# A change to a kernel

A Trainium2 kernel in raw Bass. Each change is traced through the code before it is run; then its result is given, and at the end why.

## The inputs

From the reference program:

~~~python
D_MODEL = 1024
BATCH = 1
SEQ = 512
DEPTH = 1
MEM_LEN = 256
MIX_WIDTH = D_MODEL
GDN_HEADS = 4
GDN_HEAD_DIM = 128
GDN_WIDTH = GDN_HEADS * GDN_HEAD_DIM
CFM_WIDTH = MIX_WIDTH - GDN_WIDTH
GDN_SHORT_CONV = 4
CHUNK = 64
CFM_KERNEL = 31
XATTN_HEADS = 4
XATTN_HEAD_DIM = D_MODEL // XATTN_HEADS
D_FF = 2816
FFN_CONV = 3
EPS = 1e-6
IN_COLS = 4 * GDN_WIDTH + 2 * GDN_HEADS + 2 * CFM_WIDTH
DEPTH_2 = 2
N_A_LAYERS = DEPTH_2 // 2
N_B_LAYERS = DEPTH_2 - N_A_LAYERS
RET_HEADS = 4
RET_QK_DIM = 256
RET_V_DIM = 512
RET_WIDTH = RET_HEADS * RET_V_DIM
RET_QK_WIDTH = RET_HEADS * RET_QK_DIM
RET_CHUNK = 128
ROPE_BASE = 10000.0
SB_HEADS = 8
SB_QK_DIM = 128
SB_V_DIM = 256
SB_QK_WIDTH = SB_HEADS * SB_QK_DIM
SB_WIDTH = SB_HEADS * SB_V_DIM
SB_BLOCK = 128
_drawn_inputs = setup_inputs
def setup_inputs(seed=0):
    out = dict(first_inputs(seed))
    for name, value in second_inputs(seed + 1).items():
        if name != "x":
            out[name + "_2"] = value
    return out
def setup_inputs(seed=0):
    import zlib
    import numpy as np
    out = dict(_drawn_inputs(seed))
    spreads = {}
    factors = {'cfm_ln_b': 3.114,
     'ffn_conv_b': 2.749,
     'ret_norm_post_2': 5.823,
     'kv_norm_2': 6.609,
     'sb_norm_pre_2': 6.175,
     'sb_norm_post_2': 6.991}
    for name, (base, spread) in spreads.items():
        noise = np.random.default_rng([zlib.crc32(name.encode()), seed]).standard_normal(out[name].shape)
        drawn = base * np.exp(spread * noise) if base else spread * noise
        out[name] = __import__('jax').numpy.asarray(drawn.astype(out[name].dtype))
    for name, factor in factors.items():
        out[name] = (out[name] * factor).astype(out[name].dtype)
    return out
~~~

## The kernel

This version passes the check below. Parts that the changes do not touch are left out, as marked.

~~~python
from contextlib import ExitStack
import numpy as np
import concourse.bass as bass
from concourse import mybir
F32 = mybir.dt.float32
F32R = mybir.dt.float32r
ALU = mybir.AluOpType
ACT = mybir.ActivationFunctionType
AXX = mybir.AxisListType.X
T = 512
NB = 4
EPS = 1e-6
# ... lines 13 to 38 left out
    def wait_ge(self, sem, value):
        if self.had.get(sem.name, 0) < value:
            self.had[sem.name] = value
            self.e.wait_ge(sem, value)
class Dry:
    def __init__(self):
        self.n = 0
    def wait_ge(self, *a, **k):
        return self
    def then_inc(self, *a, **k):
        return self
    matmul = transpose = activation = tensor_tensor = tensor_scalar = scalar_tensor_tensor = wait_ge
    tensor_copy = tensor_reduce = reciprocal = bn_stats = bn_aggr = memset = dma_start = wait_ge
# ... lines 52 to 54 left out
        self.both = first, last
# ... lines 56 to 111 left out
def program(nc, A, out):
    root = ExitStack()
    with root:
# ... lines 115 to 133 left out
        RC = alloc(root, "rc", [128, 16])
# ... lines 135 to 149 left out
        with ExitStack() as ph:
# ... lines 151 to 163 left out
            SMV = alloc(ph, "smv", [128, 160])
# ... lines 165 to 225 left out
        ab = SMV[:, 0:32].rearrange("p (b c) -> p b c", c=8)
        def sv(i, n=16):
            return SMV[:, 32 + i * 16:32 + i * 16 + n]
        def sv3(i):
            return sv(i).rearrange("p (b h) -> p b h", h=4)
# ... lines 231 to 260 left out
        def by_head(i, p):
            return sv3(i)[:, :, 2 * p:2 * p + 2].rearrange("p b h -> p h b")
# ... lines 263 to 278 left out
        wabh, wabl, lgt, lgp, dcv, dca = (
            sig(n) for n in ("wab_hi", "wab_lo", "logit_sbuf", "logit_ps", "decay_vec", "decay_act"))
        vtp, vts = sig("v_tok_ps"), sig("v_tok")
        gmm, gdv, gac, ggp = (sig(n) for n in ("gdn_ps", "gdn_vec", "gdn_act", "gdn_pool"))
# ... lines 283 to 293 left out
        signals = [d_prm, d_prs, xsum, d_cst, d_wab, d_mem, d_cm, d_ch, d_cs, d_dd, d_sb, *d_x, *d_h, *d_w, hi, lo, used, xh, xl,
                   x2h, x2l, sq, sa, cs, ms, pw, dg, rw, rb, hs, zero, hvp, yr, cv, cva, wabh, wabl, lgt, lgp, dcv, dca, vtp, vts,
                   gmm, gdv, gac, ggp, memh, meml, memq, mems, glv, gla, tpd, tpa, tpp, kmv, vma, gtv, gta, lnv, lna, lnp,
# ... lines 297 to 346 left out
        def tensor_program(e):
# ... lines 348 to 362 left out
            def beat():
                bg.tick()
                fg.tick()
                side.tick()
# ... lines 367 to 476 left out
            t.then_inc(*lgp("ab"))
# ... lines 478 to 481 left out
            def logits():
# ... lines 483 to 487 left out
                rel[7] = [(dcv, "ab")]
                yield
            def decay():
                yield
                pe.wait_ge(*dcv["g"])
# ... lines 493 to 495 left out
                one(b[:, 16:32], BLK, sv(1), False, True).then_inc(*gmm("cum"))
                rel[6] = [(dcv, "cum")]
                yield
                b = bank(6)
                pe.wait_ge(*dcv["cum"])
                e.transpose(b[0:16, 0:128], sv(3), IDN[:]).then_inc(*gmm("g16"))
                rel[6] = [(dcv, "g16")]
                yield
                for p in range(2):
                    for h in range(2):
                        b = bank(6 + h)
                        pe.wait_ge(*dcv["g16"])
# ... lines 508 to 511 left out
                        t.then_inc(*gmm(("grow", p, h)))
                        rel[6 + h] = [(dcv, ("diff", p, h)), (dca, ("ea", p, h))]
                    yield
                yield
            def chain(p):
# ... lines 517 to 525 left out
                t.then_inc(*gmm((p, "kk")))
# ... lines 527 to 534 left out
                t.then_inc(*gmm((p, "cs")))
# ... lines 536 to 551 left out
                t.then_inc(*gmm((p, "qk")))
# ... lines 553 to 559 left out
                t.then_inc(*gmm((p, "tl")))
                rel[A_] = [(gac, (p, "tl", 0))]
                yield
                for n_ in range(5):
# ... lines 564 to 570 left out
                    t.then_inc(*gmm((p, "lt", n_)))
# ... lines 572 to 580 left out
                    t.then_inc(*gmm((p, "tt", n_)))
                    rel[B_] = [(gdv, (p, "tt", n_ + 1))]
                    if n_ < 4:
# ... lines 584 to 588 left out
                        t.then_inc(*gmm((p, "tx", n_)))
                        rel[A_] = [(gac, (p, "tl", n_ + 1))]
                    yield
                for h in range(2):
# ... lines 593 to 596 left out
                    t.then_inc(*gmm((p, "keys", h)))
                    rel[KBANK[p][h]] = [(gdv, (p, "keys", h))]
                yield
                for h in range(2):
# ... lines 601 to 609 left out
                    t.then_inc(*gmm((p, "u", h)))
                    rel[KBANK[p][h]] = [(gac, (p, "u", h))]
                yield
                for par in range(2):
# ... lines 614 to 621 left out
                    t.then_inc(*gmm((p, "w", par)))
# ... lines 623 to 626 left out
                for n in range(8):
# ... lines 628 to 634 left out
                    t.then_inc(*gmm((p, "ws", n)))
# ... lines 636 to 641 left out
                    if n < 7:
# ... lines 643 to 646 left out
                        t.then_inc(*gmm((p, "kv", n)))
# ... lines 648 to 652 left out
                    t.then_inc(*gmm((p, "o", n)))
# ... lines 654 to 1084 left out
        def scalar_program(e):
# ... lines 1086 to 1088 left out
            def beat(n=1):
                for _ in range(n):
                    bg.tick()
                    fg.tick()
                    side.tick()
                    gp.tick()
            def ahead(n):
                while st["hi"] < min(n, NS):
                    j = st["hi"]
                    ac.wait_ge(*d_w[j % NRAW][j])
                    if j >= NSPL:
                        ac.wait_ge(*used[j - NSPL])
                    e.activation(SH[j % NSPL][:], RAW[j % NRAW][:], ACT.Copy).then_inc(*hi(j))
                    st["hi"] += 1
            def square(key, dst, src, *after):
                for w in after:
                    ac.wait_ge(*w)
                e.activation(dst, src, ACT.Square).then_inc(*sq(key))
            def y_square(b, k, src, *after):
                if k == 0 and b > 1:
                    ac.wait_ge(*rw[("h", b - 1)])
                if k == 3:
                    ac.wait_ge(*sa[("y", b, 1)])
                square(("y", b, k), SQ[(k - 1) % 2][:] if k else SA[:], src, *after)
            def y_half_square(b, k, hf, src, *after):
                if hf:
                    ac.wait_ge(*(sa[("y", b, k)] if k < 7 and b < 5 else cs[("y", b, 0)]))
                else:
                    ac.wait_ge(*sa[("y", b, 3 if k < 6 else 2)])
                square(("y", b, k, hf), half(SQ, k % 4), src, *after)
            def y_rstd(b, hf):
                ac.wait_ge(*zero["eps"])
                ac.wait_ge(*cs[("y", b, hf)])
                if b > 1:
                    ac.wait_ge(*yv[("y", b - 1, "n", 7, 1)])
                e.activation(YR[:, TH[hf]], PS[7][:, TH[hf]], ACT.Ln, scale=1.0 / 1024, bias=EPB[:]).then_inc(
                    *yr((b, hf, "ln")))
                ac.wait_ge(*yr[(b, hf, "ln")])
                e.activation(YR[:, TH[hf]], YR[:, TH[hf]], ACT.Exp, scale=-0.5).then_inc(*yr((b, hf)))
            def h_square(b, k, hf):
                if hf:
                    ac.wait_ge(*(sa if k in H_PAIR[b] else cs)[("h", b, k, 0)])
                ac.wait_ge(*hv[(b, k, hf)])
                square(("h", b, k, hf), hsq(k), H[:, k, TH[hf]])
            def tile_hi(b, k, hf, g, dst, s, key, free):
                ac.wait_ge(*hv[(b, k, hf)])
                ac.wait_ge(*free)
                e.activation(dst[:, k, TH[hf]], H[:, k, TH[hf]], ACT.Copy, scale=prm(g[0], g[1] + k)).then_inc(
                    *s((key, k, hf)))
            ac.wait_ge(*d_prm["prm"])
            e.preload_act_table_set("natural_log_exp_and_others")
            for k in range(8):
                ac.wait_ge(*d_x[k][k])
                e.activation(XH[:, k, :], xt(k), ACT.Copy, scale=prm("norm_g", k)).then_inc(*xh(("x", k)))
                for n in {0: (1,), 1: (2,), 3: (3,), 7: (4,)}.get(k, ()):
                    ahead(n)
                square(("x", k), xsq(k), xt(k))
            ac.wait_ge(*d_wab["wab"])
            e.activation(WABH[:], WAB, ACT.Copy).then_inc(*wabh(0))
            ac.wait_ge(*zero["eps"])
            ac.wait_ge(*cs["x"])
            e.activation(RB[:], PS[7][:], ACT.Ln, scale=1.0 / 1024, bias=EPB[:]).then_inc(*yr(("x", "ln")))
            ac.wait_ge(*yr[("x", "ln")])
            e.activation(RB[:], RB[:], ACT.Exp, scale=-0.5).then_inc(*yr("x"))
            ac.wait_ge(*d_prs["prs"])
            def conv_act(n):
                p, i = n // 6, n % 6
                tile = (i // 2) * 4 + 2 * p + i % 2
                dst = QKS[p][:, i, :] if i < 4 else hd(R2[p], i - 4)
                ac.wait_ge(*cv[(n, 3)])
                if p == 0:
                    ac.wait_ge(*xl[("x", 7)])
                e.activation(dst, CA[n % 2][:], ACT.Silu).then_inc(*cva(tile))
            def decay():
                yield
                ac.wait_ge(*dcv["cum"])
                e.activation(sv(5), sv(3), ACT.Exp).then_inc(*dca("eg"))
                ac.wait_ge(*dcv["rest"])
                e.activation(sv(7), sv(7), ACT.Exp).then_inc(*dca("ekd"))
                yield
# ... lines 1169 to 1175 stand in the diff
                    yield
                relu_exp(1)
                yield
            def relu_exp(p):
                ac.wait_ge(*dcv[("diff", p, 1)])
                e.activation(UA[p], UA[p], ACT.Relu, scale=-1.0).then_inc(*dca(("relu", p)))
                ac.wait_ge(*dca[("relu", p)])
                e.activation(UA[p], UA[p], ACT.Exp, scale=-1.0).then_inc(*dca(("dec", p)))
            def chain(p):
                QK = QKS[p]
                yield
                for h in range(2):
                    ac.wait_ge(*cva[2 * p + h])
                    e.activation(hd(R1[p], h), QK[:, h, :], ACT.Square).then_inc(*gac((p, "sq", h)))
                yield
                for _ in range(4):
                    yield
                ac.wait_ge(*gmm[(p, "tl")])
                e.activation(UT[p], PS[KBANK[p][0]][:], ACT.Copy).then_inc(*gac((p, "tl", 0)))
                yield
                for n_ in range(5):
                    yield
                    if n_ < 4:
                        ac.wait_ge(*gmm[(p, "tx", n_)])
                        e.activation(UT[p], PS[KBANK[p][0]][:], ACT.Copy).then_inc(*gac((p, "tl", n_ + 1)))
                    yield
                yield
                for h in range(2):
                    ac.wait_ge(*gmm[(p, "u", h)])
                    e.activation(hd(R3[p], h), PS[KBANK[p][h]][:], ACT.Copy).then_inc(*gac((p, "u", h)))
                yield
                for par in range(2):
                    ac.wait_ge(*gmm[(p, "w", par)])
                    dst = R1[p].rearrange("p (g q c) -> p g q c", q=2, c=64)[:, :, par, :]
                    e.activation(dst, g3(PS[KBANK[p][par]][:]), ACT.Copy).then_inc(*gac((p, "w", par)))
                yield
                for _ in range(16):
                    yield
                for h in range(2):
                    ac.wait_ge(*gmm[(p, "o", 7)])
                    e.activation(QK[:, h, :], PS[6 + h][:], ACT.Copy).then_inc(*gac((p, "ot", h)))
            def mem():
                for k in range(8):
                    ac.wait_ge(*d_mem["mem"])
                    e.activation(MXH[:, k, :], mt(k), ACT.Copy, scale=prm("mem_g", k)).then_inc(*memh(("m", k)))
                    if k > 2:
                        ac.wait_ge(*mems[k - 2])
                    e.activation(MSQR[k % 2] if k else MSUM[:], mt(k), ACT.Square).then_inc(*memq(k))
                    yield
                for _ in range(3):
                    yield
            tmps = [KQ[:, 2, :], KQ[:, 3, :]]
            def taps_gp(c):
                for j in range(31):
                    w = prm("cw", c * 31 + j)
                    src = CP[:, c, 2 + j:2 + j + T]
                    ac.wait_ge(*glv[(c, "glu")])
                    if j == 0:
                        e.activation(ACC[:, c, :], src, ACT.Identity, scale=w, bias=prm("cb", c)).then_inc(*tpa((c, 0)))
                    else:
                        if j >= 3:
                            ac.wait_ge(*tpp[(c, j - 2)])
                        elif c == ON_GP[1]:
                            ac.wait_ge(*tpp[(ON_GP[0], 28 + j)])
                        if "switch" in gpb:
                            ac.wait_ge(*cva[11])
                        gpb[("tmp", c, j)], gpb["last"] = tmps[j % 2], (c, j)
                        e.activation(tmps[j % 2], src, ACT.Copy, scale=w).then_inc(*tpa((c, j)))
                    yield
            gpb.pop("switch", 0)
            ahead(7)
# ... lines 1247 to 1261 stand in the diff
            beat(3)
            ahead(10)
            bg.add(chain(0))
            def glu(c, j):
                beat(3)
                ahead(j + 5)
                if c == 0:
                    conv_act(4)
                    conv_act(5)
                ac.wait_ge(*glv[(c, "sg")])
                e.activation(VF[:], VF[:], ACT.Sigmoid).then_inc(*gla(c))
                beat(3)
                ahead(j + 6)
                if c in ON_GP:
                    gp.add(taps_gp(c))
            glu(0, 6)
            side.add(mem())
            glu(1, 8)
            for n in range(6, 12):
                beat(3)
                ahead(9 + n)
                conv_act(n)
                if n == 10:
                    fg.add(chain(1))
            gpb["switch"] = gpb["last"]
            tmps[:] = [CA[0][:], CA[1][:]]
            glu(2, 16)
            glu(3, 18)
            def cfm_norm():
                for _ in range(6):
                    yield
                for c in range(4):
                    ac.wait_ge(*lnv[("xc", c)])
                    if c < 2:
                        ac.wait_ge(*onp[(1, "cs")])
                    e.activation(CSQ[c][:], ACC[:, c, :], ACT.Square).then_inc(*lnq(c))
                for _ in range(8):
                    yield
            def cfm_tail(c):
                ac.wait_ge(*lnv[("sc", c)])
                e.activation(ACC[:, c, :], ACC[:, c, :], ACT.Silu, bias=prm("lb", c)).then_inc(*lna(c))
                ac.wait_ge(*lna[c])
                ac.wait_ge(*used[39])
                e.activation(X2H[:, 4 + c, :], ACC[:, c, :], ACT.Copy).then_inc(*x2h(("2mix", 4 + c)))
            def gdn_out(p):
                if p:
                    yield
                if p:
                    ac.wait_ge(*onp[(0, "cs")])
                for h in range(2):
                    ac.wait_ge(*gac[(p, "ot", h)])
                    e.activation(SQ[h][:], QKS[p][:, h, :], ACT.Square).then_inc(*onq((p, h)))
                for _ in range(4):
                    yield
            def head_hi(k):
                ac.wait_ge(*onv[(k // 2, "fin", k % 2)])
                e.activation(X2H[:, k, :], GT[:, k, :], ACT.Copy).then_inc(*x2h(("2mix", k)))
            def mem_v(cg, j):
                for tb in range(2):
                    ac.wait_ge(*used[j + 3 if tb else (j + 3, 0)])
                    ac.wait_ge(*onv[(0, "fin", 1)])
                    ac.wait_ge(*pw["mem"])
                    e.activation(VM[:, tb, cg * 512:cg * 512 + 512], PS[2 * cg + tb][:],
                                 ACT.Copy, scale=LNC[:, 2 + tb:3 + tb]).then_inc(*vma((cg, tb)))
            bg.drain()
            side.drain()
            for i, (kind, n) in enumerate(KEYS_GATES):
                if i == 5:
                    side.add(gdn_out(0))
                if kind == "mk":
                    beat()
                    gp.tick()
                    ahead(25 + i)
                else:
                    beat(3)
                    ahead(25 + i)
                    ac.wait_ge(*gtv[n])
                    e.activation(GT[:, n, :], GT[:, n, :], ACT.Silu).then_inc(*gta(n))
            gp.drain()
            fg.drain()
# ... lines 1342 to 1363 left out
            def y_first(y, b, m, j, bk, src_used=None):
                ac.wait_ge(*used[j])
                if b:
                    y_square(b, m, PS[bk][:])
                e.activation(Y[:, m, :], PS[bk][:], ACT.Copy).then_inc(*ya((y, m)))
# ... lines 1369 to 1411 left out
            def attend(h):
# ... lines 1413 to 1415 left out
                for u in range(2):
# ... lines 1417 to 1419 left out
                    for v in range(2):
                        tb = 2 * u + v
                        e.activation(Pm[:, tb, :], PS[4 + u][:, v * 256:v * 256 + 256], ACT.Exp, scale=1.0 / 16,
# ... lines 1423 to 1520 left out
            for h in range(4):
# ... lines 1522 to 1534 left out
                for tb in range(NB):
# ... lines 1536 to 1538 left out
                    e.activation(VH[:, tb, :], PS[RVB[h][tb]][:], ACT.Copy, scale=RC[:, tb:tb + 1]).then_inc(*rta(("v", h, tb)))
# ... lines 1540 to 1546 left out
                for tb in range(NB):
# ... lines 1548 to 1550 left out
                    e.activation(GR[:, tb, :], PS[tb][:], ACT.Silu, scale=RC[:, tb:tb + 1]).then_inc(*rta(("g", h, tb)))
# ... lines 1552 to 1572 left out
            def weights(p, h):
# ... lines 1574 to 1598 left out
                e.activation(F, F, ACT.Exp, scale=-1.0).then_inc(*sta(("exp", p, h)))
# ... lines 1600 to 1607 left out
                for s in range(NB):
                    n, o = (4 - s) * 128, SOFF[s]
                    ac.wait_ge(*stv[("c", p, h, s)])
                    e.activation(ZHS[h][:, o:o + n], ZZ[:, o:o + n], ACT.Exp)
                    e.activation(ZZ[:, o:o + n], ZZ[:, o:o + n], ACT.Exp).then_inc(*sta(("w", p, h, s)))
# ... lines 1613 to 1641 left out
            for p in range(4):
# ... lines 1643 to 1651 left out
                        beat(2)
                        ahead(j + i + 5)
                    while flow["z"] < 2 * p:
                        bg.tick()
                bg.drain()
                for part in (weights, values):
                    for h in range(2):
                        bg.add(part(p, h))
                j += 4
                if p:
                    flow["hold"] = True
                    sout(p - 1)
                    flow["hold"] = False
                    j += 4
                for part in ("gv" if p == 3 else "vg"):
                    for i in range(4):
                        if part == "g" or i < 3:
                            beat(2)
                            ahead(j + i + 5)
                        if part == "g":
                            ac.wait_ge(*stv[("g", p, i)])
                            e.activation(GS[:, i, :], GS[:, i, :], ACT.Silu).then_inc(*sta(("g", p, i)))
                            flow["g"].add((p, i))
                    if part == "v":
                        for tb in range(NB):
                            ac.wait_ge(*used[j + 3 if tb == 3 else (j + 3, tb)])
                            if p:
                                ac.wait_ge(*stm[("o", p - 1, 1, 1)])
                            e.activation(VH[:, tb, :], PS[SVB[p][tb]][:], ACT.Copy,
                                         scale=RC[:, tb:tb + 1]).then_inc(*sta(("v", p, tb)))
                            if tb % 2:
                                beat()
                        ahead(j + (8 if p == 3 else 9))
                        flow["v"].add(p)
                    j += 4
            while len(bg.todo) > 1:
                bg.tick()
            sout(3)
            boundary(5, j, 0, [], 2)
        def vector_program(e):
            ve = Lane(e)
            bg, fg, side, tp = Side(), Side(), Side(), Side()
            st = {"lo": 0}
            def beat(n=1, taps=1):
                for _ in range(n):
                    bg.tick()
                    fg.tick()
                    side.tick()
                    tp.ticks(taps)
            def low(n):
                while st["lo"] < min(n, NS):
                    j = st["lo"]
                    ve.wait_ge(*hi[j])
                    e.tensor_tensor(SL[j % NSPL][:], RAW[j % NRAW][:], SH[j % NSPL][:].bitcast(F32),
                                    ALU.subtract).then_inc(*lo(j))
                    st["lo"] += 1
            def diag(dst, n, col):
                return e.tensor_tensor(dst.rearrange("p (a b) -> p a b", b=128), bm(IDN[:], n), bc(col, 128), ALU.mult)
            def mean_sq(key, n=NB):
                ve.wait_ge(*cs[(*key, h_heads(key[1])[-1], 1)])
                e.tensor_scalar(MSQ[:, 0:n], PS[4][:, 0:n], 1.0 / 1024, EPS, ALU.mult, ALU.add).then_inc(*ms(key))
            def rstd_diag(key):
                ve.wait_ge(*pw[key])
                diag(DG[:], NB, RC[:, 0:NB]).then_inc(*dg(key))
            def row_copy(key):
                ve.wait_ge(*rw[key])
                e.tensor_copy(RB[:], PS[HRB[key[1]]][:]).then_inc(*rb(key))
            ve.wait_ge(*d_prm["prm"])
            for k in range(8):
                ve.wait_ge(*xh[("x", k)])
                e.scalar_tensor_tensor(XL[:, k, :], xt(k), prm("norm_g", k), XH[:, k, :].bitcast(F32), ALU.mult,
                                       ALU.subtract).then_inc(*xl(("x", k)))
                if k:
                    ve.wait_ge(*sq[("x", k)])
                    if k > 1:
                        ve.wait_ge(*xsum[k - 1])
                    e.tensor_tensor(xsq(0), xsq(0), xsq(k), ALU.add).then_inc(*xsum(k))
                for n in {0: (1,), 1: (2,), 3: (3,), 7: (4,)}.get(k, ()):
                    low(n)
            ve.wait_ge(*wabh[0])
# ... lines 1732 to 1738 stand in the diff
                ve.wait_ge(*used[j])
                ve.wait_ge(*yr["x"])
                ve.wait_ge(*(cv[(n - 1, 3)] if n else zero["pad"]))
                e.tensor_tensor(PAD[:, 4:4 + T], PS[bk][:], RB[:], ALU.mult).then_inc(*cv((n, 0)))
                ve.wait_ge(*cv[(n, 0)])
                if n >= 2:
                    q, i2 = (n - 2) // 6, (n - 2) % 6
                    ve.wait_ge(*cva[(i2 // 2) * 4 + 2 * q + i2 % 2])
# ... lines 1747 to 1752 stand in the diff
            def decay():
                yield
                ve.wait_ge(*gmm["cum"])
                e.tensor_copy(SMV[:, 80:112], PS[6][:, 0:32]).then_inc(*dcv("cum"))
                ve.wait_ge(*dcv["cum"])
                e.tensor_tensor(sv(7), sv(4), sv(3), ALU.subtract).then_inc(*dcv("rest"))
                yield
                ve.wait_ge(*gmm["g16"])
                e.tensor_copy(G16, PS[6][0:16, 0:128]).then_inc(*dcv("g16"))
                yield
                for p in range(2):
                    for h in range(2):
                        ve.wait_ge(*gmm[("grow", p, h)])
                        b = PS[6 + h]
                        for par in range(2):
                            R = RR[par]
                            t = e.tensor_tensor(g3(UA[p][R, h * 256:h * 256 + 256]),
                                                b[R, :].rearrange("p (b q c) -> p b q c", q=2, c=64)[:, :, par, :],
                                                bc(sv3(3)[:, :, 2 * p + h][R], 64), ALU.subtract)
                            if par:
                                t.then_inc(*dcv(("diff", p, h)))
                    yield
                yield
            def chain(p):
                QK = QKS[p]
                A_, B_ = (PS[i] for i in KBANK[p])
                yield
                ve.wait_ge(*gmm[(p, "kk")])
                ve.wait_ge(*d_ch["ch"])
                KD = hd(R3[p], 0)
                e.tensor_tensor(g3(KD), g3(B_[:]), bm(csh["id64"], 8), ALU.mult).then_inc(*gdv((p, "kd")))
                ve.wait_ge(*gdv[(p, "kd")])
                e.tensor_reduce(smp(p, MSQK), g3(KD), AXX, ALU.add).then_inc(*gdv((p, "kn")))
                ve.wait_ge(*gdv[(p, "kn")])
                e.tensor_scalar(smp(p, MSQK), smp(p, MSQK), 1.0, EPS, ALU.mult, ALU.add).then_inc(*gdv((p, "msk")))
                yield
                yield
                ve.wait_ge(*gmm[(p, "cs")])
                e.tensor_scalar(smp(p, MSQK + 1), A_[:, 0:8], 1.0, EPS, ALU.mult, ALU.add).then_inc(*gdv((p, "msq")))
# ... lines 1792 to 1798 stand in the diff
                e.tensor_tensor(hb(smp(p, FK)), hb(smp(p, FJ)), by_head(7, p), ALU.mult).then_inc(*gdv((p, "fk")))
                yield
                for h in range(2):
                    ve.wait_ge(*vtp[(p, h)])
                    ve.wait_ge(*ggp[(p, "nk")])
                    e.tensor_tensor(h3(R1[p], h), A_[:].rearrange("p (b c) -> p b c", c=128),
                                    bc(smp(p, NK)[:, 4 * h:4 * h + 4], 128), ALU.mult).then_inc(*vts((p, h)))
                    if h == 0:
                        yield
                ve.wait_ge(*gmm[(p, "kk")])
                ve.wait_ge(*ggp[(p, "ul")])
                e.tensor_tensor(UL[p], UL[p], B_[:], ALU.mult).then_inc(*gdv((p, "lt")))
                ve.wait_ge(*d_ch["ch"])
                ve.wait_ge(*gdv[(p, "lt")])
                e.scalar_tensor_tensor(g3(UTT[p]), g3(UL[p]), -1.0, bm(csh["m1t"], 8), ALU.mult, ALU.mult).then_inc(
                    *gdv((p, "tta")))
                ve.wait_ge(*gdv[(p, "tta")])
                e.tensor_tensor(g3(UTT[p]), g3(UTT[p]), bm(csh["id64"], 8), ALU.add).then_inc(*gdv((p, "tt", 0)))
                yield
                ve.wait_ge(*gmm[(p, "qk")])
                e.tensor_tensor(UA[p], UA[p], B_[:], ALU.mult).then_inc(*gdv((p, "at")))
                ve.wait_ge(*ggp[(p, "rq")])
                e.tensor_tensor(smp(p, C2), smp(p, RQK + 1), smp(p, RQK + 1), ALU.mult).then_inc(*gdv((p, "c2")))
                yield
                for n_ in range(5):
                    ve.wait_ge(*gmm[(p, "lt", n_)])
                    e.scalar_tensor_tensor(g3(UX[p]), g3(A_[:]), -1.0, bm(csh["id64"], 8), ALU.mult, ALU.add).then_inc(
                        *gdv((p, "xx", n_)))
                    if n_ < 2:
                        h = n_
                        ve.wait_ge(*dca[("ea", p, h)])
                        e.tensor_tensor(QK[:, h, :], QK[:, h, :], hd(R4[p], h), ALU.mult).then_inc(*gdv((p, "qe", h)))
                        e.tensor_copy(EG[p][:, h, :], hd(R4[p], h)[:, 63:T:64]).then_inc(*gdv((p, "eg", h)))
                    yield
                    ve.wait_ge(*gmm[(p, "tx" if n_ < 4 else "tt", n_)])
                    e.tensor_copy(UTT[p], B_[:]).then_inc(*gdv((p, "tt", n_ + 1)))
                    yield
                for h in range(2):
                    ve.wait_ge(*gmm[(p, "keys", h)])
                    ve.wait_ge(*gdv[(p, "fk")])
                    ve.wait_ge(*gdv[(p, "eg", 1)])
                    ve.wait_ge(*dca["eg"])
                    b3 = (A_, B_)[h][:].rearrange("p (b c) -> p b c", c=128)
                    e.tensor_tensor(h3(R2[p], h), b3, bc(sv3(5)[:, :, 2 * p + h], 128), ALU.mult)
                    e.tensor_tensor(h3(R4[p], h), b3, bc(smp(p, FK)[:, 4 * h:4 * h + 4], 128), ALU.mult).then_inc(
                        *gdv((p, "keys", h)))
                yield
                yield
                yield
                VN = QK[:, 2:4, :].rearrange("p h (b c) -> p h b c", c=128)
                U4 = v4(R3[p])
                for n in range(8):
                    tb, R = n // 2, RR[n % 2]
                    ve.wait_ge(*gac[(p, "u", 1)])
                    ve.wait_ge(*gmm[(p, "ws", n)])
                    e.tensor_tensor(VN[R, :, tb, :], U4[R, :, tb, :],
                                    A_[R, 0:256].rearrange("p (h c) -> p h c", h=2), ALU.subtract).then_inc(
                        *gdv((p, "vn", n)))
                    yield
                    if n < 7:
                        ve.wait_ge(*gmm[(p, "kv", n)])
                        ve.wait_ge(*(gdv[(p, "s", n - 1)] if n else ggp[(p, "s0")]))
                        for h in range(2):
                            t = e.scalar_tensor_tensor(SS[:, h, :], SS[:, h, :], EG[p][:, h, n:n + 1],
                                                       B_[:, h * 128:h * 128 + 128], ALU.mult, ALU.add)
                            if h:
                                t.then_inc(*gdv((p, "s", n)))
                    yield
            def mem():
                for k in range(8):
                    ve.wait_ge(*memh[("m", k)])
                    e.scalar_tensor_tensor(MXL[:, k, :], mt(k), prm("mem_g", k), MXH[:, k, :].bitcast(F32), ALU.mult,
                                           ALU.subtract).then_inc(*meml(("m", k)))
                    yield
                yield
                ve.wait_ge(*cs["m"])
                e.tensor_scalar(LNC[:, 0:2], PS[3][:, 0:2], 1.0 / 1024, EPS, ALU.mult, ALU.add).then_inc(*ms("mem"))
                yield
                ve.wait_ge(*pw["mem"])
                diag(DG[:, 0:256], 2, LNC[:, 2:4]).then_inc(*dg("mem"))
                yield
                ve.wait_ge(*rw["mem"])
                ve.wait_ge(*dcv["cum"])
                e.tensor_copy(MRB, PS[3][:, 0:256]).then_inc(*rb("mem"))
                yield
            def taps(c):
                for q in range(31):
                    w = prm("cw", c * 31 + q)
                    src = CP[:, c, 2 + q:2 + q + T]
                    if q == 0:
                        ve.wait_ge(*glv[(c, "glu")])
                        ve.wait_ge(*zero["cp"])
                        ve.wait_ge(*xl[("x", 7)])
                        e.tensor_scalar(ACC[:, c, :], src, w, prm("cb", c), ALU.mult, ALU.add).then_inc(*tpd((c, q)))
                    else:
                        ve.wait_ge(*tpd[(c, q - 1)])
                        e.scalar_tensor_tensor(ACC[:, c, :], src, w, ACC[:, c, :], ALU.mult, ALU.add).then_inc(
                            *tpd((c, q)))
                    yield
            conv(0, 0, 0)
            low(5)
            conv(1, 1, 1)
            ve.wait_ge(*lgp["ab"])
            e.tensor_tensor(ABT, PS[4][0:8, :], RB[0:8, :], ALU.mult).then_inc(*lgt(0))
            low(6)
            conv(2, 2, 2)
            low(7)
            ve.wait_ge(*lgp["tok"])
            e.tensor_copy(SMV[:, 0:32], PS[7][:, 0:32]).then_inc(*dcv("ab"))
            ve.wait_ge(*dcv["ab"])
            av = ab[:, :, 0:4]
            e.tensor_tensor(av, av, bm(PRM[:, PCOL["dtb"]:PCOL["dtb"] + 4], 4), ALU.add).then_inc(*dcv("ab1"))
            conv(3, 3, 3)
            ve.wait_ge(*dca["ln"])
            ve.wait_ge(*dcv["ab1"])
            e.scalar_tensor_tensor(sv3(1), av, 0.0, sv3(0), ALU.max, ALU.add).then_inc(*dcv("soft"))
# ... lines 1915 to 1925 stand in the diff
            def glu(c, j):
                beat(3)
                ve.wait_ge(*used[j])
                ve.wait_ge(*lgp["tok"])
                if c:
                    ve.wait_ge(*glv[(c - 1, "glu")])
                e.tensor_tensor(VF[:], PS[GLB[c][0]][:], RB[:], ALU.mult).then_inc(*glv((c, "sg")))
                low(j + 4)
                beat(3)
                cp = CP[:, c, 32:32 + T]
                ve.wait_ge(*used[j + 1])
                if c == 3:
                    ve.wait_ge(*mems[7])
                e.tensor_tensor(cp, PS[GLB[c][1]][:], RB[:], ALU.mult).then_inc(*glv((c, "cp")))
                ve.wait_ge(*glv[(c, "cp")])
                ve.wait_ge(*gla[c])
                e.tensor_tensor(cp, cp, VF[:], ALU.mult).then_inc(*glv((c, "glu")))
                low(j + 5)
                if c not in ON_GP:
                    tp.add(taps(c))
            glu(0, 6)
            side.add(mem())
            glu(1, 8)
            for n in range(6, 12):
                beat(3)
                conv(n, 4 + n, n % 2)
                low(8 + n)
                if n == 10:
                    fg.add(chain(1))
            glu(2, 16)
            glu(3, 18)
            def cfm_norm():
                yield
                ve.wait_ge(*tpp[(0, 30)])
                ve.wait_ge(*tpd[(1, 30)])
                ve.wait_ge(*tpd[(3, 30)])
                e.tensor_tensor(CT, ACC[:, 0, :], ACC[:, 1, :], ALU.add).then_inc(*lnv(("acc", 1)))
                ve.wait_ge(*lnv[("acc", 1)])
                e.tensor_tensor(CT, CT, ACC[:, 3, :], ALU.add).then_inc(*lnv(("acc", 3)))
                yield
                ve.wait_ge(*tpp[(2, 30)])
                ve.wait_ge(*lnv[("acc", 3)])
                e.tensor_tensor(CT, CT, ACC[:, 2, :], ALU.add).then_inc(*lnv("acc"))
                for _ in range(3):
                    yield
                ve.wait_ge(*lnp["mean"])
                e.tensor_scalar(LNC[:, 4:8], PS[4][:, 0:NB], 1.0 / 512, None, ALU.mult).then_inc(*lnv("mean"))
                ve.wait_ge(*lnv["mean"])
                diag(CDG, NB, LNC[:, 4:8]).then_inc(*lnv("mdiag"))
                yield
                for c in range(4):
                    ve.wait_ge(*lnp["mrow"])
                    e.tensor_tensor(ACC[:, c, :], ACC[:, c, :], PS[5][:], ALU.subtract).then_inc(*lnv(("xc", c)))
                yield
                ve.wait_ge(*lnq[0])
                for c in range(1, 4):
                    ve.wait_ge(*lnq[c])
                    if c > 1:
                        ve.wait_ge(*lnv[("sq", c - 1)])
                    e.tensor_tensor(CSQ[0][:], CSQ[0][:], CSQ[c][:], ALU.add).then_inc(*lnv(("sq", c)))
                for _ in range(4):
                    yield
                ve.wait_ge(*lnp["var"])
                e.tensor_scalar(LNC[:, 4:8], PS[4][:, 0:NB], 1.0 / 512, EPS, ALU.mult, ALU.add).then_inc(*lnv("var"))
                yield
                yield
                ve.wait_ge(*pw["ln"])
                diag(CDG, NB, LNC[:, 8:12]).then_inc(*lnv("vdiag"))
                yield
                for c in range(4):
                    ve.wait_ge(*lnp["vrow"])
                    e.scalar_tensor_tensor(ACC[:, c, :], ACC[:, c, :], prm("lg", c), PS[5][:], ALU.mult,
                                           ALU.mult).then_inc(*lnv(("sc", c)))
                yield
            def gdn_out(p):
                if p:
                    yield
                QK = QKS[p]
                ve.wait_ge(*onp[(p, "cs")])
                ve.wait_ge(*gdv[(p, "c2")])
# ... lines 2006 to 2034 left out
            for i, (kind, n) in enumerate(KEYS_GATES):
                if i == 5:
                    side.add(gdn_out(0))
                if kind == "mk":
# ... lines 2039 to 2041 left out
                    if n == 0:
                        ve.wait_ge(*gmm[(0, "w", 1)])
# ... lines 2044 to 2141 left out
            def attend(h):
# ... lines 2143 to 2156 left out
                e.reciprocal(SX[:, 12:16], SX[:, 8:12]).then_inc(*axv(("r", h)))
# ... lines 2158 to 2226 left out
            def y_add(key, m, j, bk, before):
                ve.wait_ge(*used[j])
                ve.wait_ge(*before)
                e.tensor_tensor(Y[:, m, :], Y[:, m, :], PS[bk][:], ALU.add).then_inc(*yv(key))
# ... lines 2231 to 2537 left out
        def pool_program(e):
            po = Lane(e)
            bg, fg, side, gp = Side(), Side(), Side(), Side()
            def beat(n=1):
                for _ in range(n):
                    bg.tick()
                    fg.tick()
                    side.tick()
                    gp.tick()
# ... lines 2547 to 2575 left out
            def decay():
                for _ in range(4):
                    yield
                for p in range(2):
                    po.wait_ge(*dca[("dec", p)])
# ... lines 2581 to 2583 left out
            def chain(p):
# ... lines 2585 to 2601 left out
                for n_, s in enumerate(LEVELS):
                    po.wait_ge(*(gmm[(p, "lt", n_ - 2)] if n_ >= 2 else gdv[(p, "lt")]))
# ... lines 2604 to 2612 left out
                if p:
                    po.wait_ge(*gdv[(0, "s", 6)])
                    po.wait_ge(*gmm[(0, "o", 7)])
# ... lines 2616 to 2783 left out
def constants():
# ... lines 2785 to 2801 left out
    for h in range(4):
        lg = np.log1p(-np.exp2(-5.0 - h))
        diff = np.arange(T)[None, :] - p
        rd.append(np.where(diff >= 0, np.exp(lg * np.maximum(diff, 0)), 0.0) / 16.0)
# ... lines 2806 to 2820 left out
    I = {k: np.asarray(v) for k, v in inputs.items()}
# ... lines 2822 to 2864 left out
~~~

## The check

Each version is built for the chip and then run in the instruction-level simulator with its race detector on. The run must end, and the outputs must be finite and agree with the reference within bounds. A version can fail by a data race, a semaphore race, a deadlock, NaN or inf, wrong values, a read of memory that it has not written, or a refusal by the build. The simulator fills memory that was never written with NaN and refuses most reads of bytes that still belong to an earlier tile. The race detector takes semaphore waits and drains, with what follows from them, as order. Queue order serves between TensorE's matmuls and transposes, except in the row-tile case below; on another engine it does not order a compute instruction's write after an earlier compute instruction's read, whatever the distance. It also counts as data races, when nothing orders them, two engines on one PSUM bank and 32-partition quadrant, reads included; two matmuls from different row tiles of one tiling mode into one bank and quadrant; and two Pool instructions in which different Q7 cores both read or both write the same 16 partitions, the cores being counted from each operand's start partition. A wait on an engine's compute instruction covers its earlier compute instructions. Most reads of SBUF or PSUM bytes last written under another tensor's name are refused, padding included.

## Change 1, to the kernel above

~~~diff
--- before.py
+++ after.py
@@ -1169,7 +1169,7 @@
                 yield
                 for p in range(2):
                     for h in range(2):
-                        ac.wait_ge(*dcv[("diff", p, h)])
+                        ac.wait_ge(*gmm[("grow", p, h)])
                         e.activation(hd(R4[p], h), PS[6 + h][:], ACT.Exp).then_inc(*dca(("ea", p, h)))
                     if p:
                         relu_exp(0)
@@ -1247,15 +1247,15 @@
             ahead(8)
             for n in range(3):
                 conv_act(n)
-            ac.wait_ge(*dcv["ab1"])
-            e.activation(sv3(2), ab[:, :, 4:8], ACT.Sigmoid).then_inc(*dca("beta"))
             e.preload_act_table_set("natural_log_exp_and_others")
             e.activation(LNC[:, 12:16], PRM[:, PCOL["alog"]:PCOL["alog"] + 4], ACT.Exp).then_inc(*dca("ea"))
+            ac.wait_ge(*dcv["ab1"])
             e.activation(sv3(0), ab[:, :, 0:4], ACT.Abs).then_inc(*dca("abs"))
             ac.wait_ge(*dca["abs"])
             e.activation(sv(0), sv(0), ACT.Exp, scale=-1.0).then_inc(*dca("exp"))
             ac.wait_ge(*dca["exp"])
             e.activation(sv(0), sv(0), ACT.Ln, bias=1.0).then_inc(*dca("ln"))
+            e.activation(sv3(2), ab[:, :, 4:8], ACT.Exp, scale=-1.0).then_inc(*dca("beta"))
             conv_act(3)
             ahead(9)
             side.add(decay())
@@ -1732,7 +1732,7 @@
             e.tensor_tensor(WABL[:], WAB, WABH[:].bitcast(F32), ALU.subtract).then_inc(*wabl(0))
             ve.wait_ge(*d_cst["one"])
             ve.wait_ge(*d_prs["prs"])
-            def conv(n, j, bk):
+            def conv(n, j, bk, mid=0):
                 p, i = n // 6, n % 6
                 tile = (i // 2) * 4 + 2 * p + i % 2
                 C = CA[n % 2]
@@ -1747,6 +1747,8 @@
                 e.tensor_scalar(C[:], PAD[:, 1:1 + T], prm("gconv", tile * 4), None, ALU.mult).then_inc(
                     *cv((n, "t", 0)))
                 for q in (1, 2, 3):
+                    if q == 2:
+                        beat(mid)
                     ve.wait_ge(*cv[(n, "t", q - 1)])
                     e.scalar_tensor_tensor(C[:], PAD[:, 1 + q:1 + q + T], prm("gconv", tile * 4 + q), C[:], ALU.mult,
                                            ALU.add).then_inc(*cv((n, "t", q) if q < 3 else (n, 3)))
@@ -1792,7 +1794,7 @@
                 ve.wait_ge(*ggp[(p, "rk")])
                 e.tensor_tensor(smp(p, FJ), smp(p, RQK), smp(p, RQK), ALU.mult).then_inc(*gdv((p, "rk2")))
                 ve.wait_ge(*gdv[(p, "rk2")])
-                ve.wait_ge(*dca["beta"])
+                ve.wait_ge(*dcv["beta"])
                 e.tensor_tensor(hb(smp(p, FJ)), hb(smp(p, FJ)), by_head(2, p), ALU.mult).then_inc(*gdv((p, "fj")))
                 ve.wait_ge(*gdv[(p, "fj")])
                 ve.wait_ge(*dca["ekd"])
@@ -1915,11 +1917,14 @@
             ve.wait_ge(*dcv["soft"])
             ve.wait_ge(*dca["ea"])
             e.scalar_tensor_tensor(sv3(1), sv3(1), -1.0, bm(LNC[:, 12:16], 4), ALU.mult, ALU.mult).then_inc(*dcv("g"))
+            ve.wait_ge(*dca["beta"])
+            e.tensor_scalar(sv3(2), sv3(2), 1.0, 1.0, ALU.mult, ALU.add).then_inc(*dcv("beta1"))
+            ve.wait_ge(*dcv["beta1"])
+            e.reciprocal(sv3(2), sv3(2)).then_inc(*dcv("beta"))
             low(8)
             side.add(decay())
             beat(2)
-            conv(4, 4, 5)
-            beat()
+            conv(4, 4, 5, mid=1)
             conv(5, 5, 0)
             low(9)
             bg.add(chain(0))
~~~

### Trace

1. The hunks, in order.
- H1, ScalarE `decay()`: the wait before the Exp of `PS[6 + h]` into `hd(R4[p], h)` changes from `dcv[("diff", p, h)]` to `gmm[("grow", p, h)]`. Touches PSUM banks 6 and 7.
- H2, ScalarE: the Sigmoid into `sv3(2)` is removed; the wait on `dcv["ab1"]` moves below the `alog` Exp; an Exp with `scale=-1.0` of `ab[:, :, 4:8]` into `sv3(2)` follows the Ln and carries `dca("beta")`. The order of `dca` increments changes.
- H3, VectorE: `conv` gains `mid=0`.
- H4, VectorE: `beat(mid)` before tap `q == 2`.
- H5, VectorE `chain(p)`: waits on `dcv["beta"]` instead of `dca["beta"]`.
- H6, VectorE: `tensor_scalar` (x·1+1) and `reciprocal` in place on `sv3(2)`, with `dcv("beta1")` and `dcv("beta")`; the `beat()` between `conv(4, ...)` and `conv(5, ...)` becomes `mid=1`.

2. H1, the accesses to banks 6 and 7 in the "grow" phase.
- TensorE: `b = bank(6 + h)`, `t.then_inc(*gmm(("grow", p, h)))`, then `rel[6 + h] = [(dcv, ("diff", p, h)), (dca, ("ea", p, h))]`. The matmul lines 508 to 511 are left out.
- VectorE: `ve.wait_ge(*gmm[("grow", p, h)])`, `b = PS[6 + h]`, two `tensor_tensor` reading `b[R, :]` with `R = RR[par]`; the second carries `dcv(("diff", p, h))`.
- ScalarE: `e.activation(hd(R4[p], h), PS[6 + h][:], ACT.Exp)` reads the whole tile, every partition it has.
The definition of `RR` is left out, but `b[R, :]` is a partition slice of the tile that ScalarE reads in full, so the quadrants VectorE reads are among those ScalarE reads.

3. H1, first trip, p = 0, h = 0, bank 6. Before the change the order was grow → two VectorE reads → `dcv[("diff", 0, 0)]` → ScalarE read. Now both engines wait on the same increment, `gmm[("grow", 0, 0)]`. Does an earlier ScalarE wait already cover the diffs? In `decay()` ScalarE waits on `dcv["cum"]` and `dcv["rest"]`; VectorE increments both before `dcv("g16")` and before any diff, so their values are lower than that of `("diff", 0, 0)`.

4. ScalarE's main line between those ticks. After `side.add(decay())` comes `beat(3)`: by the printed yields, tick 1 reaches the first `yield`, tick 2 issues "eg" and "ekd", tick 3 passes an empty step. Then `ahead(10)`, `bg.add(chain(0))`, and `glu(0, 6)` opens with `beat(3)`, whose first tick issues "ea" for p = 0 (h = 0, 1), the second for p = 1, the third `relu_exp(1)`. The `Side` class is left out, so the tick of entry may shift by one. The only waits between are those of `ahead(10)` (`d_w`, `used`) and `cva[2 * p + h]` in `chain(0)`. `conv_act(4)`, which waits on `cv[(4, 3)]` from VectorE, stands after that `beat(3)`. No printed wait on a VectorE signal later than the diffs precedes the "ea" reads for p = 0.

5. Could `used[j - NSPL]` carry the order indirectly? It is a TensorE signal; it would cover `("diff", 0, 0)` only if TensorE had itself waited on that diff first. The printed place where TensorE does so is `rel[6 + h]`, and that list also holds `(dca, ("ea", p, h))`, the very read in question. TensorE cannot pass it before the ScalarE read ends, so that path cannot order the read.

6. The reverse order: does VectorE's diff follow ScalarE's read? VectorE's `decay()` waits only on `gmm` signals and `dcv["cum"]`. Its `dca` waits before it are "ln", "ea" (the `alog` Exp, another key) and "beta", all incremented before ScalarE's `decay()` starts. `ve.wait_ge(*dca[("ea", p, h)])` appears only in `chain(p)`, several ticks later. For p = 0, h = 0 the two reads of bank 6 are unordered both ways.

7. Other trips. p = 0, h = 1: bank 7, both engines wait on `("grow", 0, 1)`; same gap. p = 1, h = 0 and the last, p = 1, h = 1: `("grow", 1, h)` follows the release of p = 0's readers, so ScalarE is ordered after `("diff", 0, h)` but not after `("diff", 1, h)`. `relu_exp(0)` waits on `dcv[("diff", 0, 1)]` and stands after both p = 1 reads; `relu_exp(1)` later still. All four trips leave a pair open. The Trainium skill, "PSUM — Partial Sum Buffer", states that a ScalarE read and a VectorE read on one bank and quadrant collide, whether or not the columns are the same, and the check counts such a pair as a data race.

8. H2, the moved read. `ab[:, :, 4:8]` is written by `e.tensor_copy(SMV[:, 0:32], PS[7][:, 0:32])` with `dcv("ab")`. The new Exp follows `ac.wait_ge(*dcv["ab1"])`, a later increment of the same engine, which covers it. The `alog` Exp now runs ahead of that wait; it reads `PRM`, for which ScalarE has waited on `d_prm["prm"]` and `d_prs["prs"]`, and writes `LNC[:, 12:16]`, columns apart from the 0:12 used by the other printed lines. `sv3(2)` is `SMV[:, 64:80]`; its neighbours are the Ln on `sv(0)` = `SMV[:, 32:48]` and `conv_act(3)`, disjoint bytes. "ln" now has a lower value than "beta", and waits are looked up by key.

9. H6, values and order. 1/(exp(−x)·1 + 1) is the sigmoid of x. An overflow needs x below about −88, far from a projection of normalised input. `tensor_scalar` waits on `dca["beta"]`, `reciprocal` on `dcv["beta1"]`, so each in-place step is ordered after its writer. Both operands are fp32 SBUF from partition 0, shape [128, 4, 4]. Cycle? VectorE waits on "beta", issued directly after "ln", which needs only `dcv["ab1"]`, incremented earlier. None arises.

10. H5. `by_head(2, p)` is read after `dcv["beta"]`, the last writer of `sv3(2)`. Pool's `chain` lines 2585 to 2601 are left out; whether they read `sv(2)` is not visible.

11. H3, H4. `beat(0)` loops zero times, so only `conv(4, 4, 5, mid=1)` changes. Ticks after `side.add(decay())`: `beat(2)` gives the empty step and "cum"/"rest"; the third, `ve.wait_ge(*gmm["g16"])` and the copy to `G16`, now sits between taps 1 and 2 of conv 4. The tick count stays three. The tap after it still waits on `cv[(4, "t", 1)]`. TensorE's transpose needs `dcv["cum"]`, already issued, and VectorE no longer owes taps 2 and 3 that ScalarE's `conv_act(4)` wants only later. TensorE's ordering around that tick is left out; the printed lines show no cycle.

12. Weighing. Steps 8 to 11 close on printed waits. H1 removes the only printed edge between VectorE's and ScalarE's reads of banks 6 and 7. The detector goes by waits, not timing, so the pair should be flagged on any schedule, first at p = 0, h = 0 on bank 6. The forecast is a data race of the PSUM bank kind.

Verdict before the run: it fails with a data race (chance of passing: 4 in 100).

### Result

The version failed with a data race.

~~~text
PsumBankConflict: PSUM bank conflict (core 0): DVE READ(ps6) and the earlier Activation READ(ps6) both use PSUM bank 6, partitions 0-31, and nothing orders them: the earlier instruction is Activation instruction #41 and engine DVE is only synchronized with Activation instructions through #37.
Prior Instruction I-10177 : ACT Activation wait:S[gdn_ps]>=3 out=[dt.float32@u_x3_set:[[1024, 128], [1, 512]]] in=[dt.float32@ps6_set:[[512, 128], [1, 512]], 0, 1, 0] func=ActivationFunctionType.Exp  update:S[decay_act]++1
Current Instruction I-12450 : DVE TensorTensor wait:S[gdn_ps]>=3 out=[dt.float32@u_a0_set:[[512, 64], [1, 256]]] in=[dt.float32@ps6_set:[[512, 64], [128, 4], [1, 64]], dt.float32@smv_set+80:[[160, 64], [4, 4], [0, 64]]] op=AluOpType.subtract 
~~~

## Trying a fix

Steps 3 and 6 found this fault. DVE and Activation both wait only for `gdn_ps` >= 3, the `("grow", 0, 0)` count. The read of `ps6`, Activation #41, is the `("ea", 0, 0)` Exp; DVE is synchronized only through #37. H1's wait set it off.

~~~diff
--- before.py
+++ after.py
@@ -1170,5 +1170,5 @@
                 for p in range(2):
                     for h in range(2):
-                        ac.wait_ge(*gmm[("grow", p, h)])
+                        ac.wait_ge(*dcv[("diff", p, h)])
                         e.activation(hd(R4[p], h), PS[6 + h][:], ACT.Exp).then_inc(*dca(("ea", p, h)))
                     if p:
~~~

Each Exp again follows both VectorE reads of its bank, in all four trips, and through them the grow matmul. No signal count changes. VectorE's diffs wait on nothing that comes from these Exps except the p = 0 release, so no cycle appears. The exponential form of beta and the tick inside conv 4 stay. The remaining risk is a left-out Pool line that reads `sv3(2)` under `dca["beta"]`, which the first fault could have hidden. Chance of passing: 88 in 100.

The patched version passed the check.

The run confirms the order in the simulator; the patched version was not run on a chip. The restored wait cures the fault and adds no order that the original lacked. It gives up H1 whole: ScalarE's Exp can no longer start before VectorE's two reads of its bank. H2 to H6 stay, passed together and not tested one by one. The forecast's doubt about Pool rested on left-out lines; this run showed no fault there.

## Why change 1 failed

The rule comes from the check: two engines on one PSUM bank and quadrant need an order, reads included, and a common wait on the producer gives none between the two readers. In the original kernel ScalarE's wait on `dcv[("diff", p, h)]` gave it: the signal sits on the second of VectorE's two subtractions and covers the first.

A chip would be harmed when the reads overlap (not run): the Trainium skill, "PSUM — Partial Sum Buffer", states that such a read pair raises `PSUM_COLLISION` and that colliding readers mostly get wrong data.

The trace in hindsight. Step 3 decided it, and step 6 closed the reverse order. One clause of step 11 is false: with `mid=1` VectorE still owes taps 2 and 3 of conv 4 when it waits on `gmm["g16"]`, whereas before the change it had issued all the taps ahead of that wait; the patched version keeps `mid=1` and shows that no cycle follows. One clause of step 8 is false too: columns 0:12 are not all that the other printed lines use of `LNC`, since VectorE's `dcv("g")` instruction reads `LNC[:, 12:16]`; it waits on `dca["ea"]` first, so no fault follows. Step 2 did not need the left-out `RR`, since ScalarE reads every partition of the tile; the message names the overlap at partitions 0-31. Step 4 rested on the left-out `Side` class and step 5 on unseen TensorE lines. The "only if" of step 5 is too narrow, since a TensorE wait on any later VectorE signal would cover the diff as well; the message confirms that nothing orders this pair. Step 12 says wrongly that steps 8 to 11 close on printed waits: the doubts of steps 10 and 11, Pool's left-out `chain` lines and TensorE's order around `mid=1`, stood open. They are settled for the simulator by the patched version, which keeps those hunks and passes.

To carry over. When a wait is moved from another reader's signal to the producer's signal and the source is PSUM, list every engine that reads or writes that bank and quadrant and find the wait or drain that still orders each pair of engines; two reads need one too.
